# A change to a kernel

A Trainium2 kernel in raw Bass. Each change is traced through the code before it is run; then its result is given, and at the end why.

## The inputs

From the reference program:

~~~python
D_MODEL = 1024
BATCH = 1
SEQ = 512
DEPTH = 1
D_MIX = D_MODEL
D_HG = D_MIX // 2
HG_HEAD_DIM = 128
HG_HEADS = D_HG // HG_HEAD_DIM
D_RG = D_MIX - D_HG
RG_BLOCKS = 8
RG_BLOCK_DIM = D_RG // RG_BLOCKS
RG_CONV_W = 4
RG_CONV_LEFT = RG_CONV_W // 2
RG_C = 8.0
D_FF = 2816
CHUNK = 64
EPS = 1e-6
N_MOD = 9
IN_COLS = 5 * D_HG + 2 * D_RG
kernel_name = "hymba_hgrn2_rglru_macaron_adaln"
~~~

The reference program's inputs, by name, type and shape:

~~~text
x: float32 [1, 512, 1024]
c: float32 [1, 1024]
w_ada: float32 [1, 1024, 9216]
b_ada: float32 [1, 9216]
ffn1_norm: float32 [1, 1024]
ffn1_w1: float32 [1, 1024, 2816]
ffn1_w3: float32 [1, 1024, 2816]
ffn1_w2: float32 [1, 2816, 1024]
mix_norm: float32 [1, 1024]
w_in: float32 [1, 1024, 3584]
hg_lb_fwd: float32 [2, 512]
hg_lb_bwd: float32 [2, 512]
hg_out_norm: float32 [1, 128]
rg_conv_w: float32 [1, 4, 512]
rg_conv_b: float32 [1, 512]
rg_wa_fwd: float32 [1, 8, 64, 64]
rg_ba_fwd: float32 [1, 512]
rg_wx_fwd: float32 [1, 8, 64, 64]
rg_bx_fwd: float32 [1, 512]
rg_lam_fwd: float32 [1, 512]
rg_wa_bwd: float32 [1, 8, 64, 64]
rg_ba_bwd: float32 [1, 512]
rg_wx_bwd: float32 [1, 8, 64, 64]
rg_bx_bwd: float32 [1, 512]
rg_lam_bwd: float32 [1, 512]
w_out: float32 [1, 1024, 1024]
ffn2_norm: float32 [1, 1024]
ffn2_w1: float32 [1, 1024, 2816]
ffn2_w3: float32 [1, 1024, 2816]
ffn2_w2: float32 [1, 2816, 1024]
final_norm: float32 [1024]
~~~

## The kernel

This version passes the check below. Parts that the changes do not touch are left out, as marked.

~~~python
from contextlib import ExitStack
import numpy as np
import concourse.bass as bass
from concourse import mybir
F32 = mybir.dt.float32
F32R = mybir.dt.float32r
U8 = mybir.dt.uint8
ALU = mybir.AluOpType
ACT = mybir.ActivationFunctionType
P = 128
T = 512
D = 1024
FF = 2816
KD = D // P
KF = FF // P
TC = T // P
HEADS = 4
RT = 4
N_MOD = 9
EPS = 1e-6
UNIT = KD * P
# ... lines 22 to 29 left out
N_UNITS = U_FFN2 + 3 * KF
# ... lines 31 to 33 left out
           + [(w, 3) for w in "qfb"] + [("gate", 2), ("gate", 3)])
EVACS = [sum(w != "v" for w, _ in Z_UNITS[:m + 1]) for m in range(len(Z_UNITS))]
TANH_MIN = -1.0 + 2.0 ** -24
OUT_BLOCKS = ([(k, o) for k in range(6) for o in range(4)] + [(k, o) for k in range(5) for o in (4, 5)]
# ... lines 38 to 43 stand in the diff
_at = 0
for _name, _n in (("c", 8), ("b_ada", 72), ("norm0", 8), ("norm1", 8), ("norm2", 8), ("norm3", 8),
                  ("lb", 16), ("hg_norm", 1), ("conv_w", 16), ("conv_b", 4), ("ba", 8), ("bx", 8), ("lam", 8)):
    VEC[_name] = _at
    _at += _n
N_VEC = _at
def build(nc, xt, wu, wada, vecs_in, bd_in, consts_in, out):
    with ExitStack() as ctx:
        place = [nc.sbuf_base + (-nc.sbuf_base) % 64]
        def at(name, shape, dt, offset):
            n = int(np.prod(shape[1:])) * (1 if dt == U8 else 4)
            return nc.alloc_sbuf_tensor_at(name, shape, dt, offset=offset), offset + (n + 63) // 64 * 64
# ... lines 56 to 58 left out
        def sem(name):
            return ctx.enter_context(nc.semaphore(name))
        x = sb("x", [P, KD, T])
        h_at = place[0]
        hhi = sb("hhi", [P, KD, T], F32R)
        hlo = sb("hlo", [P, KD, T], F32R)
        raw = sb("raw", [P, 2, UNIT])
        whi = sb("whi", [P, 2, UNIT], F32R)
        wlo = sb("wlo", [P, 2, UNIT], F32R)
        vecs = sb("vecs", [P, N_VEC])
        ident = sb("ident", [P, P])
        ones = sb("ones", [P, P])
        epst = sb("epst", [P, 1])
        cs = sb("cs", [P, KD])
        mods = sb("mods", [P, N_MOD * KD])
        scale = sb("scale", [P, 3 * KD])
# ... lines 75 to 78 left out
        tmp = sb("tmp", [P, 2, T])
        small = sb("small", [P, 136])
        sp4, nsp4 = small[:, 0:8], small[:, 8:16]
        lbm, omh = small[:, 16:24], small[:, 24:32]
        nomh, omk = small[:, 120:128], small[:, 128:136]
# ... lines 84 to 94 stand in the diff
        outt, _ = at("outt", [P, KD, T], F32, arena)
        yhi, _ = at("yhi", [P, KD, T], F32R, h_at)
        ylo, _ = at("ylo", [P, KD, T], F32R, h_at + KD * T * 4)
        off = arena
        vn, off = at("vn", [P, TC, T], F32, off)
        pt, off = at("pt", [P, TC * TC, P], F32, off)
        w3, off = at("w3", [P, 2, 3, T], F32, off)
        cum, off = at("cum", [P, 2, 2, T], F32, off)
        dif, off = at("dif", [P, 2, 2, T], F32, off)
        dec, off = at("dec", [P, 2, 2, T], F32, off)
        qk, off = at("qk", [P, 2, 2, T], F32, off)
        lg, off = at("lg", [P, 2 * 517], F32, off)
        far, off = at("far", [P, 4, P], F32, off)
        tot, off = at("tot", [P, 2, TC], F32, off)
        etot, off = at("etot", [P, 2, 2, TC], F32, off)
        lgend, off = at("lgend", [P, TC], F32, off)
        masks, off = at("masks", [P, 7, P], U8, off)
        resets, off = at("resets", [P, T], F32, off)
        osb, osq = tmp[:, 0, :], tmp[:, 1, :]
        sg, off = at("sg", [P, HEADS, T], F32, off)
        xc, off = at("xc", [P, RT, T], F32, off)
        rxp, off = at("rxp", [P, RT, T + 4], F32, off)
        hr, _ = at("hr", [P, RT, T], F32, off - RT * (T + 4) * 4)
        gg, _ = at("gg", [P, RT, T], F32, off)
        ra, off = at("ra", [P, RT, T], F32, off)
        on, _ = at("on", [P, HEADS, T], F32, off)
        rt, off = at("rt", [P, RT, T], F32, off)
        ri, off = at("ri", [P, RT, T], F32, off)
        mask_f = dif[:].rearrange("p a l t -> p (a l t)")[:, 0:7 * P]
        a2 = tmp
        bd, off = at("bd", [P, 4, RT, P], F32, off)
# ... lines 126 to 137 stand in the diff
        ones_set, cs_done, small_done = sem("ones_set"), sem("cs_done"), sem("small_done")
        ada_added, mod_summed, mod_ready = sem("ada_added"), sem("mod_summed"), sem("mod_ready")
        cols_ready = sem("cols_ready")
        sq_done, sq_added, sq_used = sem("sq_done"), sem("sq_added"), sem("sq_used")
        rms_done, rinv_done = sem("rms_done"), sem("rinv_done")
        diag_done, rb_done, htmp_done = sem("diag_done"), sem("rb_done"), sem("htmp_done")
        hhi_done, hlo_done = sem("hhi_done"), sem("hlo_done")
        zq_done, gelu_done = sem("zq_done"), sem("gelu_done")
        silu_done, gate_prod, ghi_done, glo_done = sem("silu_done"), sem("gate_prod"), sem("ghi_done"), sem("glo_done")
        x_ready, out_ready, stored = sem("x_ready"), sem("out_ready"), sem("stored")
# ... lines 148 to 161 left out
        def vec(name, i=0, n=1):
            return vecs[:, VEC[name] + i:VEC[name] + i + n]
        def mod(name, i=0, n=1):
            m = MODS.index(name) * KD + i
            return mods[:, m:m + n]
        SHIFT = ("sh1", "sh2", "sh3")
        STEPS = 4 + len(LEVELS)
# ... lines 169 to 179 left out
            g = STEPS * h + s - n
            return (g // STEPS, g % STEPS) if g >= 0 else None
        block = ctx.enter_context(nc.Block())
        @block.sync
# ... lines 184 to 201 stand in the diff
                                  ).then_inc(raw_loaded[s], 16)
            for d in range(KD):
                sp_.wait_ge(out_ready, d + 1)
                sp_.dma_start(out[d * P:(d + 1) * P, :], outt[:, d, :]).then_inc(stored, 16)
            sp_.wait_ge(stored, 16 * KD)
        @block.gpsimd
        def _(pool):
            def add_squares(n, part):
                if part == 0:
                    pool.wait_ge(sq_done, KD * n + 4)
                    nc.gpsimd.tensor_tensor(sq[:, 0:2, :], sq[:, 0:2, :], sq[:, 2:4, :], ALU.add).then_inc(sq_added, 1)
                    pool.wait_ge(sq_added, 4 * n + 1)
                    nc.gpsimd.tensor_tensor(sq[:, 0, :], sq[:, 0, :], sq[:, 1, :], ALU.add).then_inc(sq_added, 1)
                else:
                    pool.wait_ge(sq_done, KD * n + 6)
                    nc.gpsimd.tensor_tensor(sq[:, 0, :], sq[:, 0, :], sq[:, 1, :], ALU.add).then_inc(sq_added, 1)
# ... lines 218 to 236 stand in the diff
            add_squares(1, 1)
            pool.wait_ge(unit_used, U_MIX)
            pool.wait_ge(sq_used, 3 * 2)
            pool.dma_start(bd[:], bd_in).then_inc(mix_loaded, 16)
            pool.dma_start(mask_f, consts_in[:, P + T:P + T + 7 * P]).then_inc(mix_loaded, 16)
            pool.dma_start(resets[:], consts_in[:, P:P + T]).then_inc(mix_loaded, 16)
# ... lines 243 to 251 left out
            for h in range(HEADS):
# ... lines 253 to 260 left out
                for i, hw in enumerate(LEVELS):
# ... lines 262 to 268 left out
                    nc.gpsimd.tensor_tensor(d5[:, :, :, 0, :], ref, c5[:, :, :, 0, :],
                                            ALU.subtract).then_inc(dif_done, 1)
# ... lines 271 to 274 left out
                    square_a(1, 3)
            for n in (2, 3):
                add_squares(n, 0)
                add_squares(n, 1)
# ... lines 279 to 285 stand in the diff
            def hi_u(u):
# ... lines 287 to 319 stand in the diff
            def ffn_up(n):
                for fp in range(2):
                    up_step(n, fp, fp, 0)
                nc.scalar.preload_act_table(ACT.Silu)
                with act.Fori(1, KF // 2) as i:
                    for fp in range(2):
                        up_step(n, 2 * i + fp, fp, i)
# ... lines 327 to 332 stand in the diff
                    hi_u(u + 2)
                    if half:
                        for d in range(4):
                            square(norm, d)
                    with act.Fori(0, (PAIR_UNITS if half else HALF_UNITS - 1) // 2) as i:
# ... lines 338 to 340 left out
                for d in range(4, KD):
                    if d < 7:
                        hi_u(u + PAIR_UNITS + d - 2)
                    square(norm, d)
                root(norm)
# ... lines 346 to 362 stand in the diff
            zi = {u: m for m, u in enumerate(Z_UNITS)}
            def z_bank(m):
                act.wait_ge(unit_used, U_MIX + m + 1)
                return bank[m % 2]
            def z_post(m):
                what, i = Z_UNITS[m]
                hi_u(U_MIX + m + 2)
                if what == "v":
                    if i == 3:
                        act.wait_ge(unit_used, U_MIX + m + 1)
# ... lines 373 to 556 left out
        def _(dve):
            def lo(j, slot):
                dve.wait_ge(hi_done, 2 * j + (slot + 1))
                nc.vector.tensor_tensor(wlo[:, slot, :], raw[:, slot, :], whi[:, slot, :],
                                        ALU.subtract).then_inc(lo_done, 1)
            def lo_u(u):
# ... lines 563 to 579 stand in the diff
                else:
# ... lines 581 to 589 stand in the diff
                dve.wait_ge(r_done, n + 1)
                nc.vector.tensor_tensor(diag[:], ident[:].unsqueeze(1).broadcast_to([P, TC, P]),
# ... lines 592 to 602 stand in the diff
                        nc.vector.scalar_tensor_tensor(tmp[:, d % 2, :], x[:, d, :], scale[:, KD * n + d:KD * n + d + 1],
                                                       rb(n), ALU.mult, ALU.mult).then_inc(htmp_done, 1)
                    if d:
                        dve.wait_ge(hhi_done, KD * n + d)
                        nc.vector.scalar_tensor_tensor(hlo[:, d - 1, :], tmp[:, (d - 1) % 2, :], mod(SHIFT[n], d - 1),
                                                       hhi[:, d - 1, :], ALU.add, ALU.subtract).then_inc(hlo_done, 1)
# ... lines 609 to 615 stand in the diff
                dve.wait_ge(silu_done, f + (KF * n + 1))
# ... lines 617 to 623 stand in the diff
                                        ALU.subtract).then_inc(glo_done, 1)
                for k in ks[2:4]:
                    ada_add(mod_j, k)
            def update(n, d, src):
                if n == 1:
                    dve.wait_ge(unit_used, U_OUT + max(OUT_BLOCKS.index((KD - 1, d)) // 8 + 1, 5 + (d > 1)))
                else:
                    dve.wait_ge(unit_used, (U_FFN1, U_FFN2)[n // 2] + 2 * KF + HALF_UNITS
                                + (0 if d < 4 else PAIR_UNITS + d - 3))
                nc.vector.scalar_tensor_tensor(x[:, d, :], src, gates[:, KD * n + d:KD * n + d + 1], x[:, d, :],
# ... lines 634 to 640 stand in the diff
                    nc.vector.scalar_tensor_tensor(scale[:, KD * (n + 1):KD * (n + 2)], mod(sc, 0, KD), 1.0,
                                                   vec(f"norm{n + 1}", 0, KD), ALU.add, ALU.mult).then_inc(cols_ready, 1)
# ... lines 643 to 649 stand in the diff
                    if n == 0 and half == 0:
                        small_values()
                    if half:
                        for d in range(4):
# ... lines 654 to 680 left out
            def small_values():
# ... lines 682 to 699 left out
                step(nc.vector.tensor_tensor(lb_e[:, 8:16], lb_e[:, 8:16], t8, ALU.mult))
                step(nc.vector.tensor_tensor(t9, lb_e[:, 0:8], lb_e[:, 8:16], ALU.add))
                step(nc.vector.tensor_tensor(t9, t9, lb_e[:, 0:8], ALU.subtract))
                step(nc.vector.tensor_scalar(omh, t9, -0.5, 0.5, ALU.mult, ALU.add))
# ... lines 704 to 732 stand in the diff
            h_split(1)
            zi = {u: m for m, u in enumerate(Z_UNITS)}
            nc.vector.memset(rxp[:, :, 0:2], 0.0).then_inc(rxp_zero, 1)
            nc.vector.memset(rxp[:, :, 2 + T:4 + T], 0.0).then_inc(rxp_zero, 1)
            conv = [0]
            def convolve(ct):
                dve.wait_ge(z_evac, ct + 1)
                dve.wait_ge(rxp_zero, 2)
                for j in range(4):
                    tap = vec("conv_w", 4 * j + ct)
                    src = rxp[:, ct, j:j + T]
                    if j == 0:
                        ins = nc.vector.tensor_scalar(xc[:, ct, :], src, tap, vec("conv_b", ct), ALU.mult, ALU.add)
                    else:
                        ins = nc.vector.scalar_tensor_tensor(xc[:, ct, :], src, tap, xc[:, ct, :], ALU.mult, ALU.add)
# ... lines 748 to 930 left out
            y_lower(6)
            rms_inverse(3, orms_done, orinv_done, odiag_done)
            o_norm(3)
# ... lines 934 to 940 stand in the diff
                update(1, d, bank[d])
            rms_inverse(2, rms_done, rinv_done, diag_done)
            lo_u(U_OUT + 9)
            h_split(2)
# ... lines 945 to 950 left out
            dve.wait_ge(rb_done, 4)
            for d in range(KD):
                nc.vector.scalar_tensor_tensor(outt[:, d, :], x[:, d, :], vec("norm3", d), rb(3), ALU.mult,
# ... lines 954 to 961 stand in the diff
            def up_step(n, f, fp, i):
                j = (U_FFN1, U_FFN2)[n] // 2 + 2 * i + fp
                if isinstance(f, int) and f == 0:
                    for t in range(KD + 2):
                        for s, k in ((0, t), (1, t - 2)):
                            if not 0 <= k < KD:
                                continue
                            if k == 0:
                                pe.wait_ge(lo_done, 2 * j + 1 + s)
                            if s == 0:
                                pe.wait_ge(hlo_done, KD * (0, 2)[n] + k + 1)
                            ins = three(bank[2 * s], s, k * P, hhi[:, k, :], hlo[:, k, :], k == 0, k == KD - 1)
                            if k == KD - 1:
                                ins.then_inc(unit_used, 1)
                    return
                for s in range(2):
                    pe.wait_ge(lo_done, 2 * j + (s + 1))
                    if not (isinstance(f, int) and f < 2) or n:
                        pe.wait_ge((silu_done, gate_prod)[s], f + (KF * n - 1))
                    for k in range(KD):
# ... lines 982 to 990 stand in the diff
                ins.then_inc(mod_summed, 1)
            def down_unit(half, slot, rhs, first, last, wait_for):
                wait_for()
                for t in range(2):
                    rhi, rlo = rhs(t)
                    for d in range(4):
                        ins = three(bank[(4, 0)[half] + d], slot, (4 * t + d) * P, rhi, rlo, first and t == 0,
                                    last and t == 1)
                ins.then_inc(unit_used, 1)
            def rhs_of(k):
                return lambda t: tuple(g[:, bass.ds(k + t, 1), :].rearrange("p a t -> p (a t)") for g in (ghi, glo))
            def ffn_down(n):
                u0 = (U_FFN1, U_FFN2)[n] + 2 * KF
                for half in range(2):
                    u = u0 + HALF_UNITS * half
                    def wait_for(u=u, half=half):
# ... lines 1007 to 1013 stand in the diff
                    with pe.Fori(0, (PAIR_UNITS - 1 if half else HALF_UNITS - 3) // 2) as i:
                        for s in range(2):
                            v = u + 1 + s
                            def wait_in(v=v, s=s, half=half):
                                pe.wait_ge(lo_done, 2 * i + (v + 1))
                                if half == 0:
                                    pe.wait_ge(glo_done, 4 * i + (KF * n + 4 + 2 * s))
                            down_unit(half, v % 2, rhs_of(4 * i + (2 + 2 * s)), False, False, wait_in)
# ... lines 1022 to 1036 left out
            def norm_sums(n, part):
                if part == 0 and n:
                    pe.wait_ge(x_ready, KD * (n - 1) + 4)
                if part < 2:
                    pe.wait_ge(sq_added, 4 * n + 2 + 2 * part)
                else:
                    pe.wait_ge(sq_done, KD * n + 8)
                slot = (0, 0, 3)[part]
                for c in range(TC):
                    ins = nc.tensor.matmul(sums(n)[:, c:c + 1], sq[:, slot, c * P:(c + 1) * P], ones[:, 0:1],
                                           start=(part == 0 and c == 0), stop=(part == 2), skip_group_check=True)
                ins.then_inc(sq_used, 1)
            def keep_busy(b, n):
                for _ in range(n):
                    nc.tensor.matmul(bank[b][:, 0:P], ident[:], ones[:], start=True, stop=True)
# ... lines 1052 to 1059 left out
            def norm_rb(n):
                pe.wait_ge(diag_done, n + 1)
                nc.tensor.matmul(rb(n), ones[:], diag[:].rearrange("p c t -> p (c t)"), start=True,
                                 stop=True).then_inc(rb_done, 1)
# ... lines 1064 to 1087 stand in the diff
            norm_turn(1, 5)
            zi = {u: m for m, u in enumerate(Z_UNITS)}
            def z_half(m, part):
                u = U_MIX + m
                what, i = Z_UNITS[m]
                if part == 0:
                    pe.wait_ge(lo_done, u + 1)
                if what == "v":
# ... lines 1096 to 1101 left out
                    for c in range(TC):
                        dst, cc = bank[2 + c], slice(c * P, (c + 1) * P)
# ... lines 1104 to 1248 left out
def layout(inputs):
# ... lines 1250 to 1254 left out
        units.append(np.stack([_col_units(w1), _col_units(w3)], axis=1).reshape(2 * KF, P, UNIT))
# ... lines 1256 to 1259 left out
    z = _col_units(w_in)
    units.append(np.stack([v[t] if what == "v" else z[Z_COLUMN[what] // P + t] for what, t in Z_UNITS]))
    w_out = i["w_out"][0]
    units.append(_block_units(np.concatenate([w_out[T:], w_out[:T]]), OUT_BLOCKS))
# ... lines 1264 to 1269 stand in the diff
            _cols(i["hg_out_norm"][0]), _cols(i["rg_conv_w"][0].reshape(-1)), _cols(i["rg_conv_b"][0])]
    for a, b in (("rg_ba_fwd", "rg_ba_bwd"), ("rg_bx_fwd", "rg_bx_bwd"), ("rg_lam_fwd", "rg_lam_bwd")):
        vecs += [_cols(i[a][0]), _cols(i[b][0])]
    bd = np.zeros((P, 4, RT, P), np.float32)
# ... lines 1274 to 1296 left out
~~~

## The check

Each version is built for the chip and then run in the instruction-level simulator with its race detector on. The run must end, and the outputs must be finite and agree with the reference within bounds. A version can fail by a data race, a semaphore race, a deadlock, NaN or inf, wrong values, a read of memory that it has not written, or a refusal by the build. The simulator fills memory that was never written with NaN and refuses most reads of bytes that still belong to an earlier tile. The race detector takes semaphore waits and drains, with what follows from them, as order. Queue order serves between TensorE's matmuls and transposes, except in the row-tile case below; on another engine it does not order a compute instruction's write after an earlier compute instruction's read, whatever the distance. It also counts as data races, when nothing orders them, two engines on one PSUM bank and 32-partition quadrant, reads included; two matmuls from different row tiles of one tiling mode into one bank and quadrant; and two Pool instructions in which different Q7 cores both read or both write the same 16 partitions, the cores being counted from each operand's start partition. A wait on an engine's compute instruction covers its earlier compute instructions. Most reads of SBUF or PSUM bytes last written under another tensor's name are refused, padding included.

## Change 1, to the kernel above

~~~diff
--- before.py
+++ after.py
@@ -38,6 +38,8 @@
               + [(k, o) for k in (6, 7) for o in range(4)] + [(k, o) for k in (5, 6, 7) for o in (4, 5)]
               + [(k, o) for o in (6, 7) for k in range(KD)])
 Z_COLUMN = {"q": 0, "f": 512, "b": 1024, "v": 1536, "g": 2048, "rx": 2560, "gate": 3072}
+BLOCKS = 4
+ON_PE = (4, 2, 2, 0)
 MODS = ("sc1", "sh1", "g1", "sh2", "sc2", "g2", "sh3", "sc3", "g3")
 MOD_AT = {"sh1": 0, "sc1": 1, "g1": 2, "sh2": 3, "sc2": 4, "g2": 5, "sh3": 6, "sc3": 7, "g3": 8}
 VEC = {}
@@ -84,11 +86,17 @@
         half_b, half_gain = small[:, 56:72], small[:, 72:73]
         arena = place[0]
         off = arena
+        early, off = at("early", [P, BLOCKS, KD, T], F32, off)
+        raw2, off = at("raw2", [P, 2, UNIT], F32, off)
+        whi2, off = at("whi2", [P, 2, UNIT], F32R, off)
+        wlo2, off = at("wlo2", [P, 2, UNIT], F32R, off)
+        off = arena
         ghi, off = at("ghi", [P, KF, T], F32R, off)
         glo, off = at("glo", [P, KF, T], F32R, off)
         sq, off = at("sq", [P, 4, T], F32, off)
         silu_sb, off = at("silu_sb", [P, T], F32, off)
         g32, off = at("g32", [P, T], F32, off)
+        sq0, _ = at("sq0", [P, KD, T], F32, off)
         ada, off = at("ada", [P, 4, D], F32, off)
         acc, off = at("acc", [P, D], F32, off)
         fin, off = at("fin", [P, D], F32, off)
@@ -126,12 +134,22 @@
         psum = ctx.enter_context(nc.psum_tensor("psum", [P, 8, T], F32))
         bank = [psum[:, b, :] for b in range(8)]
         modp = psum[:, 5, 0:8]
+        xr, rbs = sq, g32
+        def modq(q):
+            return bank[(5, 4)[q % 2]][:, 0:4]
+        def of_block(t, q):
+            return t[:, 0:2 * KD].rearrange("p (m d) -> p m d", m=2)[:, :, 2 * q:2 * q + 2]
         def sums(n):
             return bank[(6, 6, 0, 6, 7)[n]][:, 0:TC]
         def rb(n):
             return bank[(7, 7, 1, 7, 7)[n]]
-        vecs_loaded, x_loaded, mix_loaded = sem("vecs_loaded"), sem("x_loaded"), sem("mix_loaded")
-        ada_first = [sem(f"ada_first{i}") for i in range(4)]
+        vecs_loaded, mix_loaded = sem("vecs_loaded"), sem("mix_loaded")
+        x_loaded = [sem(f"x_loaded{i}") for i in range(4)]
+        first_loaded = [sem(f"first_loaded{i}") for i in range(4 * BLOCKS)]
+        first_added, block_summed, block_ready, xr_done = (sem("first_added"), sem("block_summed"), sem("block_ready"),
+                                                           sem("xr_done"))
+        rb_copied = sem("rb_copied")
+        extra_loaded = [sem(f"extra_loaded{i}") for i in range(2)]
         ada_loaded = [sem(f"ada_loaded{i}") for i in range(4)]
         raw_loaded = [sem(f"raw_loaded{i}") for i in range(2)]
         hi_done, lo_done, unit_used = sem("hi_done"), sem("lo_done"), sem("unit_used")
@@ -184,18 +202,20 @@
         def _(sp_):
             sp_.dma_start(vecs[:], vecs_in).then_inc(vecs_loaded, 16)
             sp_.dma_start(ident[:], consts_in[:, 0:P]).then_inc(vecs_loaded, 16)
-            for k in range(4):
-                sp_.dma_start(ada[:, k, :], wada[k]).then_inc(ada_first[k], 16)
-            for i in range(2):
-                n = KD // 2
-                sp_.dma_start(x[:, n * i:n * i + n, :], xt[T * i:T * i + T].rearrange("(d p) t -> p d t", p=P)
-                              ).then_inc(x_loaded, 16)
-            for k in range(4, 16):
-                sp_.wait_ge(ada_added, k - 3)
-                sp_.dma_start(ada[:, k % 4, :], wada[k]).then_inc(ada_first[k % 4], 16)
-            for u in range(2):
-                sp_.dma_start(raw[:, u, :], wu[u]).then_inc(raw_loaded[u], 16)
-            with sp_.Fori(1, N_UNITS // 2) as j:
+            for i in range(4):
+                n = KD // 4
+                sp_.dma_start(x[:, n * i:n * i + n, :], xt[n * P * i:n * P * i + n * P].rearrange("(d p) t -> p d t", p=P)
+                              ).then_inc(x_loaded[i], 16)
+            for q in range(BLOCKS):
+                for i in range(4):
+                    n = 4 * q + i
+                    sp_.dma_start(early[:, q, 2 * i:2 * i + 2, :].rearrange("p k c -> p (k c)"), wada[n]
+                                  ).then_inc(first_loaded[n], 16)
+                if q < 2:
+                    for u in range(2):
+                        sp_.dma_start((raw, raw2)[q][:, u, :], wu[2 * q + u]
+                                      ).then_inc((raw_loaded, extra_loaded)[q][u], 16)
+            with sp_.Fori(2, N_UNITS // 2) as j:
                 for s in range(2):
                     sp_.wait_ge(lo_done, 2 * j + (s - 1))
                     sp_.dma_start(raw[:, s, :], wu[bass.ds(2 * j + s, 1)].rearrange("a p n -> p (a n)")
@@ -218,19 +238,30 @@
                     pool.wait_ge(sq_done, KD * n + 7)
                     pool.wait_ge(sq_added, 4 * n + 3)
                     nc.gpsimd.tensor_tensor(sq[:, 0, :], sq[:, 0, :], sq[:, 2, :], ALU.add).then_inc(sq_added, 1)
-            add_squares(0, 0)
-            add_squares(0, 1)
+            def lower(u, raw, up, low):
+                pool.wait_ge(hi_done, u + 1)
+                nc.gpsimd.tensor_tensor(low[:, u % 2, :], raw[:, u % 2, :], up[:, u % 2, :], ALU.subtract
+                                        ).then_inc(lo_done, 1)
+            def x_rooted(d):
+                nc.gpsimd.tensor_tensor(xr[:, d - 4, :], x[:, d, :], rbs[:], ALU.mult).then_inc(xr_done, 1)
+            for u in range(2):
+                lower(u, raw, whi, wlo)
+            pool.wait_ge(rb_copied, 1)
+            x_rooted(4)
+            x_rooted(5)
+            for u in range(2, 4):
+                lower(u, raw2, whi2, wlo2)
+            x_rooted(6)
+            x_rooted(7)
+            pool.wait_ge(sq_added, 4)
+            pool.wait_ge(first_loaded[-1], 16)
             for k in range(8):
-                pool.wait_ge(ada_added, 13 + k)
+                if k >= 4:
+                    pool.wait_ge(ada_added, k - 3)
                 pool.dma_start(ada[:, k % 4, :], wada[16 + k]).then_inc(ada_loaded[k % 4], 16)
-                if k == 3:
-                    for u in range(2):
-                        pool.wait_ge(hi_done, u + 1)
-                        nc.gpsimd.tensor_tensor(wlo[:, u, :], raw[:, u, :], whi[:, u, :], ALU.subtract
-                                                ).then_inc(lo_done, 1)
             with pool.Fori(3, N_MOD) as j:
                 for k in range(8):
-                    pool.wait_ge(ada_added, 8 * j + (k - 3))
+                    pool.wait_ge(ada_added, 8 * j + (k - 19))
                     pool.dma_start(ada[:, k % 4, :], wada[bass.ds(8 * j + k, 1)].rearrange("a p n -> p (a n)")
                                    ).then_inc(ada_loaded[k % 4], 16)
             add_squares(1, 0)
@@ -279,7 +310,7 @@
         @block.scalar
         def _(act):
             def hi(j, slot):
-                act.wait_ge(raw_loaded[slot], 16 * (j + 1))
+                act.wait_ge(raw_loaded[slot], 16 if isinstance(j, int) and j == 0 else 16 * j)
                 if not (isinstance(j, int) and j == 0):
                     act.wait_ge(unit_used, 2 * j + (slot - 1))
                 nc.scalar.activation(whi[:, slot, :], raw[:, slot, :], ACT.Copy).then_inc(hi_done, 1)
@@ -287,33 +318,57 @@
                 if u < N_UNITS:
                     hi(u // 2, u % 2)
             def square(n, d):
-                if n == 0:
-                    act.wait_ge(x_loaded, 16 * 2)
-                else:
-                    act.wait_ge(x_ready, KD * (n - 1) + d + 1)
-                if d >= 4:
-                    act.wait_ge(sq_used, 3 * n + 1)
-                elif n:
-                    act.wait_ge(sq_used, 3 * n)
+                act.wait_ge(x_ready, KD * (n - 1) + d + 1)
+                act.wait_ge(sq_used, 3 * n + (d >= 4))
                 nc.scalar.activation(sq[:, d % 4, :], x[:, d, :], ACT.Square).then_inc(sq_done, 1)
             def root(n):
                 act.wait_ge(sq_used, 3 * (n + 1))
                 nc.scalar.activation(rms[:], sums(n), ACT.Sqrt, bias=epst[:], scale=1.0 / D).then_inc(rms_done, 1)
+            def first_square(d):
+                act.wait_ge(x_loaded[d // 2], 16)
+                nc.scalar.activation(sq0[:, d, :], x[:, d, :], ACT.Square).then_inc(sq_done, 1)
+            def hi_extra(slot):
+                act.wait_ge(extra_loaded[slot], 16)
+                nc.scalar.activation(whi2[:, slot, :], raw2[:, slot, :], ACT.Copy).then_inc(hi_done, 1)
+            def first_h(d):
+                q = d // 2
+                if d < 4:
+                    act.wait_ge(block_ready, 2 * q + 1)
+                    act.wait_ge(htmp_done, d + 1)
+                    nc.scalar.activation(hhi[:, d, :], tmp[:, d % 2, :], ACT.Identity, bias=mod("sh1", d)
+                                         ).then_inc(hhi_done, 1)
+                else:
+                    act.wait_ge(block_ready, 2 * q + 2)
+                    act.wait_ge(xr_done, d - 3)
+                    nc.scalar.activation(hhi[:, d, :], xr[:, d - 4, :], ACT.Identity, bias=mod("sh1", d),
+                                         scale=scale[:, d:d + 1]).then_inc(hhi_done, 1)
+                    act.wait_ge(hlo_done, d - 1)
+                    nc.scalar.activation(tmp[:, d % 2, :], xr[:, d - 4, :], ACT.Identity, bias=mod("sh1", d),
+                                         scale=scale[:, d:d + 1]).then_inc(htmp_done, 1)
             def h_upper(n):
-                if n == 0:
-                    act.wait_ge(mod_ready, 2)
                 for d in range(KD):
                     act.wait_ge(htmp_done, KD * n + d + 1)
                     nc.scalar.activation(hhi[:, d, :], tmp[:, d % 2, :], ACT.Identity,
                                          bias=mod(SHIFT[n], d)).then_inc(hhi_done, 1)
+            def hi_second(slot):
+                act.wait_ge(raw_loaded[slot], 32)
+                act.wait_ge(unit_used, slot + 1)
+                nc.scalar.activation(whi[:, slot, :], raw[:, slot, :], ACT.Copy).then_inc(hi_done, 1)
             def up_step(n, f, fp, i):
                 j = (U_FFN1, U_FFN2)[n] // 2 + 2 * i + fp
-                hi(j + 1, 0)
+                is_early = isinstance(f, int) and KF * n + f < 2
+                if not is_early:
+                    hi(j + 1, 0)
+                elif f:
+                    hi_second(0)
                 act.wait_ge(unit_used, 2 * j + 1)
                 if not (isinstance(f, int) and KF * n + f == 0):
                     act.wait_ge(gate_prod, f + KF * n)
                 nc.scalar.activation(silu_sb[:], bank[fp], ACT.Silu).then_inc(silu_done, 1)
-                hi(j + 1, 1)
+                if not is_early:
+                    hi(j + 1, 1)
+                elif f:
+                    hi_second(1)
                 act.wait_ge(gate_prod, f + (KF * n + 1))
                 nc.scalar.activation(ghi[:, bass.ds(f, 1), :].rearrange("p a t -> p (a t)"), g32[:],
                                      ACT.Copy).then_inc(ghi_done, 1)
@@ -327,6 +382,10 @@
             def ffn_down(n):
                 norm = (1, 3)[n]
                 u0 = (U_FFN1, U_FFN2)[n] + 2 * KF
+                if n == 0:
+                    act.wait_ge(small_done, 1)
+                    nc.scalar.activation(small[:, 32:40], small[:, 32:40], ACT.Exp).then_inc(cs_done, 1)
+                    nc.scalar.activation(small[:, 40:56], small[:, 40:56], ACT.Exp).then_inc(cs_done, 1)
                 nc.scalar.preload_act_table(ACT.Sqrt)
                 for half in range(2):
                     u = u0 + HALF_UNITS * half
@@ -346,17 +405,21 @@
                 hi_u(u + HALF_UNITS + 1)
             act.wait_ge(vecs_loaded, 32)
             nc.scalar.activation(cs[:], vec("c", 0, 8), ACT.Silu).then_inc(cs_done, 1)
-            act.wait_ge(small_done, 1)
-            nc.scalar.activation(small[:, 32:40], small[:, 32:40], ACT.Exp).then_inc(cs_done, 1)
-            nc.scalar.activation(small[:, 40:56], small[:, 40:56], ACT.Exp).then_inc(cs_done, 1)
             nc.scalar.preload_act_table(ACT.Sqrt)
             for d in range(KD):
-                square(0, d)
+                first_square(d)
             act.wait_ge(ones_set, 2)
             root(0)
             hi(0, 0)
+            first_h(0)
             hi(0, 1)
-            h_upper(0)
+            first_h(1)
+            act.wait_ge(htmp_done, 2)
+            nc.scalar.activation(rbs[:], rb(0), ACT.Copy).then_inc(rb_copied, 1)
+            hi_extra(0)
+            hi_extra(1)
+            for d in range(2, KD):
+                first_h(d)
             ffn_up(0)
             ffn_down(0)
             h_upper(1)
@@ -563,17 +626,14 @@
                 if u < N_UNITS:
                     lo(u // 2, u % 2)
             def ada_add(j, k):
-                if isinstance(j, int) and j < 2:
-                    dve.wait_ge(ada_first[k % 4], 32 * j + 16 * (k // 4 + 1))
-                else:
-                    dve.wait_ge(ada_loaded[k % 4], 32 * j + (16 * (k // 4 + 1) - 64))
-                if not (isinstance(j, int) and j == 0 and k == 0):
-                    dve.wait_ge(ada_added, 8 * j + k)
+                dve.wait_ge(ada_loaded[k % 4], 32 * j + (16 * (k // 4 + 1) - 64))
+                if not (isinstance(j, int) and j == 2 and k == 0):
+                    dve.wait_ge(ada_added, 8 * j + (k - 16))
                 dst = acc
                 if k == 7:
                     dst = fin
-                    if not (isinstance(j, int) and j == 0):
-                        dve.wait_ge(mod_summed, 1 * j)
+                    if not (isinstance(j, int) and j == 2):
+                        dve.wait_ge(mod_summed, j - 2)
                 if k == 0:
                     nc.vector.tensor_scalar(dst[:], ada[:, k % 4, :], cs[:, k:k + 1], None,
                                             ALU.mult).then_inc(ada_added, 1)
@@ -581,9 +641,59 @@
                     nc.vector.scalar_tensor_tensor(dst[:], ada[:, k % 4, :], cs[:, k:k + 1], acc[:], ALU.mult,
                                                    ALU.add).then_inc(ada_added, 1)
             def mod_bias(j):
-                dve.wait_ge(mod_summed, j + 1)
+                dve.wait_ge(mod_summed, j - 1)
                 nc.vector.tensor_tensor(mods[:, bass.ds(8 * j, 8)], modp, vecs[:, bass.ds(8 * j + VEC["b_ada"], 8)],
                                         ALU.add).then_inc(mod_ready, 1)
+            def add_first_squares(i):
+                dve.wait_ge(sq_done, 4 * i + 4)
+                a = 4 * i
+                nc.vector.tensor_tensor(sq0[:, a:a + 2, :], sq0[:, a:a + 2, :], sq0[:, a + 2:a + 4, :], ALU.add
+                                        ).then_inc(sq_added, 1)
+                dve.wait_ge(sq_added, 2 * i + 1)
+                nc.vector.tensor_tensor(sq0[:, a, :], sq0[:, a, :], sq0[:, a + 1, :], ALU.add).then_inc(sq_added, 1)
+            def block_add(q, k):
+                n = sum(KD - ON_PE[i] for i in range(q)) + k - ON_PE[q]
+                half = slice(T * (q % 2), T * (q % 2) + T)
+                dve.wait_ge(first_loaded[4 * q + k // 2], 16)
+                dst = acc[:, half]
+                if k == KD - 1:
+                    dst = fin[:, half]
+                    if q >= 2:
+                        dve.wait_ge(block_summed, q - 1)
+                if k == ON_PE[q]:
+                    if q >= 2:
+                        dve.wait_ge(first_added, n)
+                    nc.vector.tensor_scalar(dst, early[:, q, k, :], cs[:, k:k + 1], None, ALU.mult).then_inc(first_added, 1)
+                else:
+                    dve.wait_ge(first_added, n)
+                    nc.vector.scalar_tensor_tensor(dst, early[:, q, k, :], cs[:, k:k + 1], acc[:, half], ALU.mult,
+                                                   ALU.add).then_inc(first_added, 1)
+            def block_columns(q):
+                dve.wait_ge(block_summed, q + 1)
+                nc.vector.tensor_tensor(of_block(mods, q), modq(q).rearrange("p (m d) -> p m d", m=2),
+                                        of_block(vecs[:, VEC["b_ada"]:VEC["b_ada"] + 2 * KD], q), ALU.add
+                                        ).then_inc(block_ready, 1)
+                dve.wait_ge(block_ready, 2 * q + 1)
+                d = 2 * q
+                nc.vector.scalar_tensor_tensor(scale[:, d:d + 2], mod("sc1", d, 2), 1.0, vec("norm0", d, 2), ALU.add,
+                                               ALU.mult).then_inc(block_ready, 1)
+            def first_tmp(d):
+                dve.wait_ge(block_ready, 2 * (d // 2) + 2)
+                if d >= 2:
+                    dve.wait_ge(hlo_done, d - 1)
+                    dve.wait_ge(rb_copied, 1)
+                nc.vector.scalar_tensor_tensor(tmp[:, d % 2, :], x[:, d, :], scale[:, d:d + 1],
+                                               rb(0) if d < 2 else rbs[:], ALU.mult,
+                                               ALU.mult).then_inc(htmp_done, 1)
+            def first_lower(d):
+                dve.wait_ge(hhi_done, d + 1)
+                if d < 4:
+                    nc.vector.scalar_tensor_tensor(hlo[:, d, :], tmp[:, d % 2, :], mod("sh1", d), hhi[:, d, :], ALU.add,
+                                                   ALU.subtract).then_inc(hlo_done, 1)
+                else:
+                    dve.wait_ge(htmp_done, d + 1)
+                    nc.vector.tensor_tensor(hlo[:, d, :], tmp[:, d % 2, :], hhi[:, d, :], ALU.subtract
+                                            ).then_inc(hlo_done, 1)
             def rms_inverse(n, done, r_done, d_done):
                 dve.wait_ge(done, n + 1)
                 nc.vector.reciprocal(rinv[:], rms[:]).then_inc(r_done, 1)
@@ -592,11 +702,8 @@
                                         rinv[:].unsqueeze(2).broadcast_to([P, TC, P]), ALU.mult).then_inc(d_done, 1)
             def h_split(n):
                 dve.wait_ge(rb_done, n + 1)
-                dve.wait_ge(cols_ready, 2 * n + 1)
+                dve.wait_ge(cols_ready, 2 * n)
                 for d in range(KD + 1):
-                    if n == 0 and d == 1:
-                        mod_bias(1)
-                        dve.wait_ge(mod_ready, 2)
                     if d < KD:
                         if d >= 2:
                             dve.wait_ge(hlo_done, KD * n + d - 1)
@@ -609,7 +716,9 @@
             def up_step(n, f, fp, i, mod_j=None):
                 j = (U_FFN1, U_FFN2)[n] // 2 + 2 * i + fp
                 ks = range(4 * fp, 4 * fp + 4) if mod_j is not None else ()
-                lo(j + 1, 0)
+                after_first = not (isinstance(f, int) and KF * n + f == 0)
+                if after_first:
+                    lo(j + 1, 0)
                 for k in ks[0:2]:
                     ada_add(mod_j, k)
                 dve.wait_ge(unit_used, 2 * j + 2)
@@ -617,7 +726,8 @@
                 if not (isinstance(f, int) and KF * n + f == 0):
                     dve.wait_ge(glo_done, f + KF * n)
                 nc.vector.tensor_tensor(g32[:], silu_sb[:], bank[2 + fp], ALU.mult).then_inc(gate_prod, 1)
-                lo(j + 1, 1)
+                if after_first:
+                    lo(j + 1, 1)
                 dve.wait_ge(ghi_done, f + (KF * n + 1))
                 nc.vector.tensor_tensor(glo[:, bass.ds(f, 1), :].rearrange("p a t -> p (a t)"), g32[:],
                                         ghi[:, bass.ds(f, 1), :].rearrange("p a t -> p (a t)"),
@@ -634,7 +744,7 @@
                                                ALU.mult, ALU.add).then_inc(x_ready, 1)
             def columns(n):
                 g, sc = ("g1", "g2", "g3")[n], ("sc2", "sc3")[n] if n < 2 else None
-                dve.wait_ge(mod_ready, N_MOD)
+                dve.wait_ge(mod_ready, N_MOD - 2)
                 nc.vector.tensor_scalar(gates[:, KD * n:KD * n + KD], mod(g, 0, KD), (0.5, 1.0, 0.5)[n], None,
                                         ALU.mult).then_inc(cols_ready, 1)
                 if sc:
@@ -643,7 +753,7 @@
             def ffn_down(n):
                 branch, u0 = (0, 2)[n], (U_FFN1, U_FFN2)[n] + 2 * KF
                 columns(branch)
-                dve.wait_ge(cols_ready, (3, 6)[n])
+                dve.wait_ge(cols_ready, (2, 5)[n])
                 for half in range(2):
                     u = u0 + HALF_UNITS * half
                     lo_u(u + 2)
@@ -704,29 +814,37 @@
                 step(nc.vector.tensor_tensor(lbm, t9, omh, ALU.add))
                 nc.vector.tensor_scalar(nomh, omh, -1.0, None, ALU.mult)
                 nc.vector.tensor_scalar(omk, lbm, -1.0, 1.0, ALU.mult, ALU.add).then_inc(small_done, 1)
+            add_first_squares(0)
             dve.wait_ge(cs_done, 1)
-            for k in range(8):
-                ada_add(0, k)
-            for k in range(8):
-                ada_add(1, k)
-                if k == 3:
-                    mod_bias(0)
-                if k == 4:
-                    rms_inverse(0, rms_done, rinv_done, diag_done)
-            dve.wait_ge(mod_ready, 1)
-            nc.vector.scalar_tensor_tensor(scale[:, 0:KD], mod("sc1", 0, KD), 1.0, vec("norm0", 0, KD), ALU.add,
-                                           ALU.mult).then_inc(cols_ready, 1)
-            h_split(0)
+            block_add(0, 4)
+            add_first_squares(1)
+            for k in range(5, KD):
+                block_add(0, k)
+            rms_inverse(0, rms_done, rinv_done, diag_done)
+            block_columns(0)
+            dve.wait_ge(rb_done, 1)
+            for q in range(BLOCKS):
+                if q:
+                    for k in range(ON_PE[q], KD):
+                        block_add(q, k)
+                    block_columns(q)
+                if q < 2:
+                    first_tmp(2 * q)
+                    first_tmp(2 * q + 1)
+                first_lower(2 * q)
+                first_lower(2 * q + 1)
             for fp in range(2):
-                up_step(0, fp, fp, 0, 2)
-            with dve.Fori(1, 7) as i:
+                up_step(0, fp, fp, 0)
+            for fp in range(2):
+                up_step(0, 2 + fp, fp, 1, 2)
+            with dve.Fori(2, 8) as i:
                 for fp in range(2):
-                    up_step(0, 2 * i + fp, fp, i, i + 2)
-                mod_bias(i + 1)
+                    up_step(0, 2 * i + fp, fp, i, i + 1)
+                mod_bias(i)
             for fp in range(2):
-                up_step(0, 14 + fp, fp, 7)
+                up_step(0, 16 + fp, fp, 8)
             mod_bias(8)
-            with dve.Fori(8, KF // 2) as i:
+            with dve.Fori(9, KF // 2) as i:
                 for fp in range(2):
                     up_step(0, 2 * i + fp, fp, i)
             ffn_down(0)
@@ -934,7 +1052,7 @@
             lo_u(U_OUT + 5)
             y_lower(7)
             columns(1)
-            dve.wait_ge(cols_ready, 5)
+            dve.wait_ge(cols_ready, 4)
             for d in range(KD):
                 if d in (0, 4, 7):
                     lo_u(U_OUT + (6 if d == 0 else 7 if d == 4 else 8))
@@ -954,8 +1072,8 @@
                                                ALU.mult).then_inc(out_ready, 1)
         @block.tensor
         def _(pe):
-            def three(dst, slot, col, rhi, rlo, start, stop):
-                a, b = whi[:, slot, col:col + P], wlo[:, slot, col:col + P]
+            def three(dst, slot, col, rhi, rlo, start, stop, up=whi, low=wlo):
+                a, b = up[:, slot, col:col + P], low[:, slot, col:col + P]
                 nc.tensor.matmul(dst, a, rhi, start=start, stop=False)
                 nc.tensor.matmul(dst, a, rlo, start=False, stop=False)
                 return nc.tensor.matmul(dst, b, rhi, start=False, stop=stop)
@@ -982,9 +1100,9 @@
                         ins = three(bank[2 * s + fp], s, k * P, hhi[:, k, :], hlo[:, k, :], k == 0, k == KD - 1)
                     ins.then_inc(unit_used, 1)
             def mod_sum(j):
-                pe.wait_ge(ada_added, 8 * j + 8)
-                if not (isinstance(j, int) and j == 0):
-                    pe.wait_ge(mod_ready, 1 * j)
+                pe.wait_ge(ada_added, 8 * j - 8)
+                if not (isinstance(j, int) and j == 2):
+                    pe.wait_ge(mod_ready, j - 2)
                 for t in range(KD):
                     ins = nc.tensor.matmul(modp[:, t:t + 1], fin[:, t * P:(t + 1) * P], ones[:, 0:1], start=True,
                                            stop=True)
@@ -1007,7 +1125,7 @@
                         pe.wait_ge(lo_done, u + 1)
                         if half == 0:
                             pe.wait_ge(glo_done, KF * n + 2)
-                            pe.wait_ge(mod_ready, N_MOD)
+                            pe.wait_ge(mod_ready, N_MOD - 2)
                         else:
                             pe.wait_ge(glo_done, KF * n + KF)
                     down_unit(half, u % 2, rhs_of(0), True, False, wait_for)
@@ -1064,24 +1182,80 @@
             pe.wait_ge(vecs_loaded, 32)
             pe.wait_ge(ones_set, 2)
             pe.wait_ge(sq_done, 1)
-            keep_busy(4, 11)
-            norm_sums(0, 0)
-            mod_sum(0)
-            keep_busy(4, 7)
-            norm_sums(0, 1)
-            norm_sums(0, 2)
-            keep_busy(4, 3)
+            def block_direct(q, k):
+                pe.wait_ge(cs_done, 1)
+                pe.wait_ge(first_loaded[4 * q + k // 2], 16)
+                if q >= 2 and k == 0:
+                    pe.wait_ge(block_ready, 2 * q - 3)
+                for c in range(4):
+                    nc.tensor.matmul(modq(q)[:, c:c + 1], early[:, q, k, c * P:(c + 1) * P], cs[:, k:k + 1],
+                                     start=(k == 0 and c == 0), stop=False, skip_group_check=True)
+            def block_sums(q):
+                pe.wait_ge(first_added, sum(KD - n for n in ON_PE[:q + 1]))
+                if q >= 2:
+                    pe.wait_ge(block_ready, 2 * q - 3)
+                for c in range(4):
+                    ins = nc.tensor.matmul(modq(q)[:, c:c + 1], fin[:, T * (q % 2) + c * P:T * (q % 2) + (c + 1) * P],
+                                           ones[:, 0:1], start=(ON_PE[q] == 0 and c == 0), stop=(c == 3),
+                                           skip_group_check=True)
+                ins.then_inc(block_summed, 1)
+            def first_norm_sums(i):
+                pe.wait_ge(sq_added, 2 * i + 2)
+                for c in range(TC):
+                    ins = nc.tensor.matmul(sums(0)[:, c:c + 1], sq0[:, 4 * i, c * P:(c + 1) * P], ones[:, 0:1],
+                                           start=(i == 0 and c == 0), stop=(i == 1), skip_group_check=True)
+                ins.then_inc(sq_used, 1 + i)
+            def first_unit(u, ks):
+                pe.wait_ge(lo_done, u + 1)
+                up, low = ((whi, wlo), (whi2, wlo2))[u // 2]
+                for k in ks:
+                    pe.wait_ge(hlo_done, k + 1)
+                    ins = three(bank[2 * (u % 2) + u // 2], u % 2, k * P, hhi[:, k, :], hlo[:, k, :], k == 0, k == KD - 1,
+                                up, low)
+                if KD - 1 in ks:
+                    ins.then_inc(unit_used, 1)
+            keep_busy(7, 16)
+            block_direct(0, 0)
+            block_direct(0, 1)
+            first_norm_sums(0)
+            block_direct(0, 2)
+            block_direct(0, 3)
+            first_norm_sums(1)
+            keep_busy(7, 4)
+            block_sums(0)
             norm_rb(0)
-            keep_busy(4, 8)
-            mod_sum(1)
-            keep_busy(4, 8)
+            keep_busy(4, 10)
+            first_unit(0, range(0, 2))
+            block_direct(1, 0)
+            block_direct(1, 1)
+            first_unit(1, range(0, 2))
+            block_sums(1)
+            block_direct(2, 0)
+            block_direct(2, 1)
+            for k in range(2, 4):
+                for u in range(2):
+                    first_unit(u, range(k, k + 1))
+            first_unit(2, range(0, 4))
+            block_sums(2)
+            first_unit(3, range(0, 4))
+            for k in range(4, 6):
+                for u in range(2):
+                    first_unit(u, range(k, k + 1))
+            block_sums(3)
+            for u in range(2, 4):
+                first_unit(u, range(4, 6))
+            for u in range(4):
+                first_unit(u, range(6, 8))
             for fp in range(2):
-                up_step(0, fp, fp, 0)
-            with pe.Fori(1, 8) as i:
+                up_step(0, 2 + fp, fp, 1)
+            up_step(0, 4, 0, 2)
+            mod_sum(2)
+            up_step(0, 5, 1, 2)
+            with pe.Fori(3, 9) as i:
                 up_step(0, 2 * i, 0, i)
-                mod_sum(i + 1)
+                mod_sum(i)
                 up_step(0, 2 * i + 1, 1, i)
-            with pe.Fori(8, KF // 2) as i:
+            with pe.Fori(9, KF // 2) as i:
                 for fp in range(2):
                     up_step(0, 2 * i + fp, fp, i)
             ffn_down(0)
@@ -1264,6 +1438,8 @@
     ffn(i["ffn2_w1"][0], i["ffn2_w3"][0], i["ffn2_w2"][0])
     order = [MOD_AT[m] for m in MODS]
     wada = i["w_ada"][0].reshape(KD, P, N_MOD, D).transpose(2, 0, 1, 3)[order].reshape(N_MOD * KD, P, D)
+    head = wada[:2 * KD].reshape(2, 4, 2, P, BLOCKS, 2 * P).transpose(4, 1, 3, 2, 0, 5).reshape(4 * BLOCKS, P, D)
+    wada = np.concatenate([head, wada[2 * KD:]])
     vecs = [_cols(i["c"][0]), _cols(i["b_ada"][0].reshape(N_MOD, D)[order].reshape(-1)),
             _cols(i["ffn1_norm"][0]), _cols(i["mix_norm"][0]), _cols(i["ffn2_norm"][0]), _cols(i["final_norm"]),
             _cols(i["hg_lb_fwd"][0]), _cols(i["hg_lb_bwd"][0]), _cols(i["hg_lb_fwd"][1]), _cols(i["hg_lb_bwd"][1]),
~~~

### Trace

1. The hunks, in order.
- Constants `BLOCKS = 4`, `ON_PE = (4, 2, 2, 0)`.
- Arena: `early`, `raw2`, `whi2`, `wlo2` from `arena`, under `ghi`/`glo`; `sq0` placed at the offset of `ada`.
- `xr, rbs = sq, g32`; `modq` in banks 5 and 4; new semaphores.
- SP: four `x` loads, sixteen `early` loads, units 0 to 3; ring loop from j=2.
- Pool: `lower`, `x_rooted`; `ada` loads re-gated.
- ACT: `hi` count, `first_square`, `hi_extra`, `first_h`, `hi_second`; the Exps move to `ffn_down(0)`.
- DVE: `ada_added`, `mod_*` and `cols_ready` counts shifted; block functions; `after_first`; new prologue.
- PE: `three(up, low)`, block sums, `first_unit`, new loop bounds.
- Layout: `head` reorders the first 16 `wada` rows.

2. Space and aliases. `early` is 4·8·512·4 = 65536 B and `raw2`, `whi2`, `wlo2` are 8192 B each, ending at 90112. `ghi` plus `glo` is 2·22·2048 = 90112, so `sq` is not overlapped. `sq0` is 16384 B, exactly `ada` (4·1024·4). Nothing grows. The first `ghi` write follows `gate_prod >= 1`, which follows `unit_used >= 2`. On PE that comes after `block_sums(3)`, which waited `first_added >= 24`, the last read of `early`. `raw2`, `whi2`, `wlo2` lie at 65536 to 90112, under `glo[10:]` (45056 + 10·2048 = 65536), written long after unit 3.

3. Can the `ada` DMA overwrite `sq0` under a reader? `sq0` is written by `first_square`, summed by `add_first_squares`, and read on PE by `first_norm_sums(1)` (`sq0[:, 4, :]`) after `sq_added >= 4`. Pool's printed gates are `sq_added >= 4` and `first_loaded[-1]`, which alone do not cover PE. Earlier on Pool stands `pool.wait_ge(rb_copied, 1)`. That ACT copy follows `root(0)`, which waited `sq_used >= 3` (1 from i=0, 2 from i=1). So both PE reads precede the DMA issue.

4. `raw_loaded`. Slot s gets 16 for unit s, then one load per j from 2, so unit 2j+s brings 16·j for j ≥ 2. `hi(j, slot)` waits `16 * j`, but 32 is what j=2 brings: 16 (unit s) + 16 = 32 = 16·2, agreeing. ACT n=0: f=0 makes no `hi`; f=1 runs `hi_second` (raw 32, `unit_used >= slot+1`); the loop i=1, fp=0 has j=2 and calls `hi(3, ·)` at 48, with `unit_used >= 5+slot`. `hi_done` order is 0,1, extra 2,3, second 4,5, then 6 onward. SP at j=2 waits `lo_done >= 3+s`, past Pool's reads of `raw`.

5. `lo_done` has two incrementers. Pool gives 1 to 4; DVE's first is `lo(2, 0)` at f=1, waiting `hi_done >= 5`. Are they ordered? DVE at f=0 waits `unit_used >= 2`; unit 1's increment comes after PE's `first_unit(3, range(0, 4))`, which waited `lo_done >= 4`. That also frees `wlo` slot 0, since `hi_second(0)` waited `unit_used >= 1`.

6. `htmp_done` has two incrementers: DVE 1 to 4, ACT 5 to 8. ACT's first (d=4) follows its wait `htmp_done >= 4` in `first_h(3)`. `sq_added` (DVE 1 to 4, then Pool) is separated by Pool's wait for 4.

7. `tmp` reuse. DVE `first_tmp(2)` waits `hlo_done >= 1`, which covers ACT's read through `hhi_done`. ACT d=4 writes `tmp[0]` after `hlo_done >= 3`; d=7 after 6. Each is the `first_lower(d-2)` that last read the slot.

8. Bank 7. PE `keep_busy(7, ·)` precedes `norm_rb(0)` in queue order. DVE reads it in `first_tmp(0)`, `(1)` after `rb_done >= 1`; ACT's copy waits `htmp_done >= 2`; d ≥ 2 reads `rbs` after `rb_copied`. No two engines meet there.

9. Banks 5 and 4. `block_direct(1, 0)` writes bank 4 after `keep_busy(4, 10)`; DVE reads it after `block_summed >= 2`. `block_direct(2, 0)` waits `block_ready >= 1`; `block_sums(3)` waits `>= 3`, the read of q=1. The Trainium skill, "PSUM — Partial Sum Buffer", allows one `first_mm` on the first matmul with later groups on disjoint columns overwriting; here start is only at k=0, c=0 (or c=0 for q=3), and no other start hits that bank between. `mod_sum(2)` on bank 5 follows `ada_added >= 8`, after `block_columns(2)`. Units 0 to 3 use banks 0, 2, 1, 3, matching `bank[2*s + fp]`.

10. `acc`/`fin`. `first_added` totals 4, 10, 16, 24. q=1, k=2 writes the other half with no wait; q=2, k=2 waits n=10; `fin` writes for q ≥ 2 wait `block_summed >= q-1`. Does `ada_add(2, 0)`, which skips its wait, overwrite `acc` under a block read? `block_columns(3)` waited `block_summed >= 4`, hence `first_added >= 24`. The same wait covers `fin` at j=2, k=7.

11. `xr` and `rbs`. Pool writes `sq[0..3]` after `rb_copied`, whose ACT predecessors waited every `x_loaded`. The `g32` overwrite at f=0 follows `unit_used >= 2`, hence `hlo_done >= 8`, `hhi_done >= 8`, `xr_done >= 4`. `square(1, d)` is a later ACT write after later cross-engine waits on ACT.

12. Mod counts. `ada_added` after (j, k) is 8(j-2)+k+1; `mod_sum(j)` waits 8j-8, agreeing. Pool j=3, k=0 waits 5, the read of slot 0 at k=4. DVE adds j=2 in f=2,3 and j=i+1 in i=2..7; `mod_bias` runs 2..8, total 7 = `N_MOD - 2`. PE `mod_sum(2)` stands after f=4, whose product DVE reaches later; DVE's k=7 of j=3 (f=5) waits `mod_summed >= 1`, available. `cols_ready` loses one increment: 2, 4, 5, and `2*n` for n=1, 2.

13. Prologue deadlock? PE `first_unit(0, 0..1)` needs `hlo_done` 1, 2 from DVE, needing ACT `first_h(0)`, `(1)`, needing only block 0. `first_unit(2, ·)` needs Pool's `lower(2)`, after `hi_extra`, which precedes `first_h(2)`. `block_sums(2)` needs DVE past `first_lower(3)`, available. `first_unit(3, ·)`, then k=4 needs `xr_done` 1, already given. No cycle appears.

14. The moved Exps wait `small_done >= 1` before ACT's `hi_u(u + 2)`. `small_values()` is called in DVE `ffn_down(0)` after `lo_u(u + 2)`, which needs that `hi`: hi_done for unit u+2 comes only after ACT passes the wait. In the passing code the Exps ran in the prologue on the same wait, before any `ffn_down`, so the first increment cannot come from that call; it must come from earlier code. The producing lines (654 to 699) are left out.

15. Layout. `head[4q+i][p]` is ordered (kk, m, c), so `early[:, q, k, :]` holds sc1 then sh1 for d = 2q, 2q+1, and `modq` columns map to (m, dd) as `of_block` expects. ACT d ≥ 4 forms scale·x·rb + shift, the same value. The `cs_done >= 1` waits see only the Silu at that time.

16. No fault follows from the printed lines. The riskiest new access is the `ada` DMA over `sq0`, closed by `pool.wait_ge(rb_copied, 1)` through `root(0)`. The unseen `small_done` producers are the residual risk. The version is expected to pass.

Verdict before the run: it passes the check (chance of passing: 66 in 100).

### Result

The version passed the check. It also gave the right result on a Trainium2 chip.

## Why change 1 passed

A near version failed with a data race:

~~~text
PsumBankConflict: PSUM bank conflict (core 0): Activation READ(psum) and the earlier DVE READ(psum) both use PSUM bank 7, partitions 0-31, and nothing orders them: the earlier instruction is DVE instruction #21 and engine Activation is only synchronized with DVE instructions through #20.
[cut]
~~~

From that version to this one:

~~~diff
--- before.py
+++ after.py
@@ -413,8 +413,8 @@
             hi(0, 0)
             first_h(0)
-            act.wait_ge(rb_done, 1)
-            nc.scalar.activation(rbs[:], rb(0), ACT.Copy).then_inc(rb_copied, 1)
             hi(0, 1)
             first_h(1)
+            act.wait_ge(htmp_done, 2)
+            nc.scalar.activation(rbs[:], rb(0), ACT.Copy).then_inc(rb_copied, 1)
             hi_extra(0)
             hi_extra(1)
@@ -682,5 +682,7 @@
                 if d >= 2:
                     dve.wait_ge(hlo_done, d - 1)
-                nc.vector.scalar_tensor_tensor(tmp[:, d % 2, :], x[:, d, :], scale[:, d:d + 1], rb(0), ALU.mult,
+                    dve.wait_ge(rb_copied, 1)
+                nc.vector.scalar_tensor_tensor(tmp[:, d % 2, :], x[:, d, :], scale[:, d:d + 1],
+                                               rb(0) if d < 2 else rbs[:], ALU.mult,
                                                ALU.mult).then_inc(htmp_done, 1)
             def first_lower(d):
~~~

The tightest place is PSUM bank 7, where `norm_rb(0)` leaves `rb(0)` and two engines read it: DVE in `first_tmp` and ACT in the copy into `rbs`. The check, the message and the Trainium skill, "PSUM — Partial Sum Buffer", agree on the rule: two engines on one bank and quadrant collide, reads against reads included, unless a wait orders them.

In the near version the copy waited only `act.wait_ge(rb_done, 1)`, which orders it after the PE write alone. It stood after `first_h(0)`, whose waits reach `htmp_done >= 1`, the increment of `first_tmp(0)`. The message says ACT is synchronized with DVE through #20, while #21 reads bank 7. `first_tmp(1)` directly follows `first_tmp(0)`, so #21 is likely `first_tmp(1)`.

This version moves the copy behind `first_h(1)` and `act.wait_ge(htmp_done, 2)`, so both DVE reads have finished. `first_h(1)` already waits that count, so the move carries the order. The second hunk closes the other direction: for `d >= 2`, `first_tmp` waits `rb_copied` and reads `rbs[:]` in SBUF. With the first hunk alone, `first_tmp(2)` would read bank 7 with no wait on the copy (not run). In the kernel before the change, the printed lines show only DVE reading `rb(0)`, in `h_split`, after `rb_done`.

The trace in hindsight. Step 8 decided it: it named `act.wait_ge(htmp_done, 2)` and the switch to `rbs` after `rb_copied`, the lines that the near version lacked. Step 16 ranked the `ada` load over `sq0` above bank 7, but its closing chain holds. Step 14 rested on the left-out producers of `small_done`; the pass settles that the moved Exps do not deadlock. Step 11 closed the later `sq` writes without quoting the waits, and the pass settles that no race was reported there.

To carry over. When a change adds a second engine that reads a PSUM result, list every reader of that bank and quadrant and check that each pair on different engines is ordered by a wait in one direction or the other; a wait on the producing matmul alone does not order the readers.
